# A change to a kernel

A Trainium2 kernel in Tile for eight cores. Each change is traced through the code before it is run; then its result is given, and at the end why.

## The reference

~~~python
import math
import jax, jax.numpy as jnp
from jax import lax
import numpy as np
D_MODEL = 2048
BATCH = 1
SEQ = 256
DEPTH = 1
CHUNK = 64
EPS = 1e-6
ATTN_WIDTH = D_MODEL // 2
HEAD_DIM = 64
N_Q_HEADS = ATTN_WIDTH // HEAD_DIM
N_KV_HEADS = max(1, N_Q_HEADS // 8)
Q_PER_KV = N_Q_HEADS // N_KV_HEADS
WINDOW = 128
WINDOW_CHUNKS = max(1, WINDOW // CHUNK)
KEY_BLOCK = WINDOW_CHUNKS * CHUNK
RET_WIDTH = D_MODEL - ATTN_WIDTH
RET_HEAD_DIM = 256
N_RET_HEADS = RET_WIDTH // RET_HEAD_DIM
D_FF = 4 * D_MODEL
KV_WIDTH = N_KV_HEADS * HEAD_DIM
IN_COLS = ATTN_WIDTH + 2 * KV_WIDTH + 4 * RET_WIDTH
N_MOD = 6
kernel_name = "hybrid_swa_sink_retention_block"
def _alibi_slopes(n_heads):
    return np.array([2.0 ** (-8.0 * (h + 1) / n_heads) for h in range(n_heads)], dtype=np.float32)
def _retention_log_gammas(n_heads):
    return np.log(1.0 - 2.0 ** (-5.0 - np.arange(n_heads, dtype=np.float64))).astype(np.float32)
def rmsnorm(x, g):
    xf = x.astype(jnp.float32)
    y = xf * lax.rsqrt(jnp.mean(xf * xf, axis=-1, keepdims=True) + EPS)
    return (y * g.astype(jnp.float32)).astype(x.dtype)
def modulate(h, shift, scale):
    return h * (1.0 + scale[:, None, :]) + shift[:, None, :]
def _band(t, n_chunks):
    parts = []
    for w in range(WINDOW_CHUNKS - 1, -1, -1):
        shifted = jnp.pad(t, ((0, 0), (w, 0), (0, 0), (0, 0), (0, 0)))[:, :n_chunks]
        parts.append(shifted)
    return jnp.concatenate(parts, axis=2)
def sliding_window_attention(q, k, v, sinks):
    b, t = q.shape[0], q.shape[1]
    n_chunks = t // CHUNK
    qc = q.reshape(b, n_chunks, CHUNK, N_KV_HEADS, Q_PER_KV, HEAD_DIM)
    kb = _band(k.reshape(b, n_chunks, CHUNK, N_KV_HEADS, HEAD_DIM), n_chunks)
    vb = _band(v.reshape(b, n_chunks, CHUNK, N_KV_HEADS, HEAD_DIM), n_chunks)
    scores = jnp.einsum('bcqhgd,bckhd->bchgqk', qc, kb).astype(jnp.float32) * (HEAD_DIM ** -0.5)
    q_pos = (WINDOW_CHUNKS - 1) * CHUNK + np.arange(CHUNK)
    k_pos = np.arange(KEY_BLOCK)
    dist = jnp.asarray(np.abs(q_pos[:, None] - k_pos[None, :]).astype(np.float32))
    slopes = jnp.asarray(_alibi_slopes(N_Q_HEADS)).reshape(N_KV_HEADS, Q_PER_KV)
    scores = scores - slopes[:, :, None, None] * dist
    key_chunk = jnp.arange(n_chunks)[:, None] - (WINDOW_CHUNKS - 1) + jnp.asarray(k_pos // CHUNK)[None, :]
    valid = (key_chunk >= 0)[None, :, None, None, None, :]
    scores = jnp.where(valid, scores, jnp.float32(-1e30))
    s = sinks.astype(jnp.float32).reshape(N_KV_HEADS, Q_PER_KV)[None, None, :, :, None, None]
    m = jnp.maximum(jnp.max(scores, axis=-1, keepdims=True), s)
    p = jnp.exp(scores - m)
    probs = p / (jnp.sum(p, axis=-1, keepdims=True) + jnp.exp(s - m))
    out = jnp.einsum('bchgqk,bckhd->bcqhgd', probs.astype(v.dtype), vb)
    return out.reshape(b, t, N_Q_HEADS * HEAD_DIM)
def retention(q, k, v):
    b, t = q.shape[0], q.shape[1]
    n_chunks = t // CHUNK
    f32 = jnp.float32
    def to_chunks(a):
        return a.astype(f32).reshape(b, n_chunks, CHUNK, N_RET_HEADS, RET_HEAD_DIM).transpose(1, 0, 3, 2, 4)
    qc, kc, vc = to_chunks(q), to_chunks(k) * (RET_HEAD_DIM ** -0.5), to_chunks(v)
    log_g = jnp.asarray(_retention_log_gammas(N_RET_HEADS))
    idx = jnp.arange(CHUNK, dtype=f32)
    intra_decay = jnp.exp(log_g[:, None, None] * jnp.abs(idx[:, None] - idx[None, :]))
    cross_decay = jnp.exp(log_g[:, None] * (idx + 1.0))
    state_decay = jnp.exp(log_g[:, None] * (CHUNK - 1.0 - idx))
    chunk_decay = jnp.exp(log_g * CHUNK)
    def step(state, xs):
        qi, ki, vi = xs
        a = jnp.einsum('bhqd,bhkd->bhqk', qi, ki) * intra_decay[None]
        o = jnp.einsum('bhqk,bhkv->bhqv', a, vi)
        o = o + jnp.einsum('bhqd,bhdv->bhqv', qi, state) * cross_decay[None, :, :, None]
        state = state * chunk_decay[None, :, None, None] + jnp.einsum(
            'bhkd,bhkv->bhdv', ki * state_decay[None, :, :, None], vi)
        return state, o
    s0 = jnp.zeros((b, N_RET_HEADS, RET_HEAD_DIM, RET_HEAD_DIM), f32)
    _, outs = lax.scan(step, s0, (qc, kc, vc))
    return outs.transpose(1, 0, 3, 2, 4).reshape(b, t, N_RET_HEADS, RET_HEAD_DIM)
def head_group_norm(y, g):
    mu = jnp.mean(y, axis=-1, keepdims=True)
    var = jnp.mean(jnp.square(y - mu), axis=-1, keepdims=True)
    yn = (y - mu) * lax.rsqrt(var + EPS)
    return yn.reshape(y.shape[0], y.shape[1], -1) * g.astype(jnp.float32)
def setup_float32(seed: int = 0) -> dict:
    key = jax.random.key(0)
    ks = jax.random.split(key, 16)
    f32 = jnp.float32
    nrm = lambda k, shape, s: jax.random.normal(k, shape, f32) * s
    return {
        "x": nrm(ks[0], (BATCH, SEQ, D_MODEL), 1.0),
        "c": nrm(ks[1], (BATCH, D_MODEL), 1.0),
        "w_ada": nrm(ks[2], (DEPTH, D_MODEL, N_MOD * D_MODEL), 0.5 * D_MODEL ** -0.5),
        "b_ada": nrm(ks[3], (DEPTH, N_MOD * D_MODEL), 0.01),
        "g_mix": 1.0 + nrm(ks[4], (DEPTH, D_MODEL), 0.02),
        "w_in": nrm(ks[5], (DEPTH, D_MODEL, IN_COLS), D_MODEL ** -0.5),
        "beta_attn": 1.0 + nrm(ks[6], (DEPTH, ATTN_WIDTH), 0.02),
        "sinks": nrm(ks[7], (DEPTH, N_Q_HEADS), 1.0),
        "g_ret": 1.0 + nrm(ks[8], (DEPTH, RET_WIDTH), 0.02),
        "w_out": nrm(ks[9], (DEPTH, D_MODEL, D_MODEL), D_MODEL ** -0.5),
        "g_ffn": 1.0 + nrm(ks[10], (DEPTH, D_MODEL), 0.02),
        "w1": nrm(ks[11], (DEPTH, D_MODEL, D_FF), D_MODEL ** -0.5),
        "w2": nrm(ks[12], (DEPTH, D_FF, D_MODEL), D_FF ** -0.5),
        "g_final": 1.0 + nrm(ks[13], (D_MODEL,), 0.02),
    }
def reference_float32(x, c, w_ada, b_ada, g_mix, w_in, beta_attn, sinks, g_ret, w_out, g_ffn, w1, w2, g_final):
    b, t, _ = x.shape
    for layer in range(DEPTH):
        mod = c @ w_ada[layer] + b_ada[layer]
        sh1, sc1, gt1, sh2, sc2, gt2 = jnp.split(mod, N_MOD, axis=-1)
        h = modulate(rmsnorm(x, g_mix[layer]), sh1, sc1)
        proj = h @ w_in[layer]
        cuts = np.cumsum([ATTN_WIDTH, KV_WIDTH, KV_WIDTH, RET_WIDTH, RET_WIDTH, RET_WIDTH])
        qa, ka, va, qr, kr, vr, gr = jnp.split(proj, cuts, axis=-1)
        ya = sliding_window_attention(
            qa.reshape(b, t, N_Q_HEADS, HEAD_DIM),
            ka.reshape(b, t, N_KV_HEADS, HEAD_DIM),
            va.reshape(b, t, N_KV_HEADS, HEAD_DIM),
            sinks[layer]) * beta_attn[layer]
        yr = retention(qr.reshape(b, t, N_RET_HEADS, RET_HEAD_DIM),
                       kr.reshape(b, t, N_RET_HEADS, RET_HEAD_DIM),
                       vr.reshape(b, t, N_RET_HEADS, RET_HEAD_DIM))
        yr = (jax.nn.silu(gr.astype(jnp.float32)) * head_group_norm(yr, g_ret[layer])).astype(x.dtype)
        y = jnp.concatenate([ya.astype(x.dtype), yr], axis=-1) @ w_out[layer]
        x = x + gt1[:, None, :] * y
        h2 = modulate(rmsnorm(x, g_ffn[layer]), sh2, sc2)
        f = jnp.square(jax.nn.relu(h2 @ w1[layer])) @ w2[layer]
        x = x + gt2[:, None, :] * f
    return rmsnorm(x, g_final)
_drawn_inputs = setup_float32
def setup_float32(seed=0):
    import zlib
    import numpy as np
    out = dict(_drawn_inputs(seed))
    spreads = {}
    factors = {'b_ada': 2.878,
     'g_mix': 5.408,
     'beta_attn': 25.723,
     'sinks': 8.0,
     'g_ret': 38.336,
     'g_ffn': 18.901,
     'g_final': 7.88}
    for name, (base, spread) in spreads.items():
        noise = np.random.default_rng([zlib.crc32(name.encode()), seed]).standard_normal(out[name].shape)
        drawn = base * np.exp(spread * noise) if base else spread * noise
        out[name] = __import__('jax').numpy.asarray(drawn.astype(out[name].dtype))
    for name, factor in factors.items():
        out[name] = (out[name] * factor).astype(out[name].dtype)
    return out
def setup_inputs():
    return {k: jnp.asarray(v).astype(jnp.bfloat16) for k, v in setup_float32(0).items()}
def reference(**inputs):
    out = reference_float32(**{k: v.astype(jnp.float32) for k, v in inputs.items()})
    return jax.tree.map(lambda v: v.astype(jnp.bfloat16), out)
~~~

## The kernel

This version passes the check below. Parts that the changes do not touch are left out, as marked.

~~~python
import numpy as np
import ml_dtypes
import concourse.bass as bass
from concourse import mybir
from concourse.kernels.custom_comms.operand import DstId, remote_transfer
from concourse.libnrt import PhysicalAddress
from concourse.replica_groups import get_dma_mask_from_physical, logical_to_physical_core_id
BF = mybir.dt.bfloat16
F32 = mybir.dt.float32
ALU = mybir.AluOpType
ACTF = mybir.ActivationFunctionType
AX = mybir.AxisListType
CORES = ("core_a", "core_b", "hbm")
EPS = 1e-6
def input_shard_spec():
    return {
        "w_out": (None, None, CORES),
        "w1": (None, None, CORES),
        "w2": (None, CORES, None),
        "g_ffn": (None, CORES),
        "g_final": (CORES,),
    }
def _slopes():
    slopes = np.array([2.0 ** (-8.0 * (h + 1) / 16) for h in range(16)], dtype=np.float32)
    return -np.repeat(slopes.reshape(8, 2), 64, axis=1).reshape(8, 128, 1)
def _decay():
    log_g = np.log(1.0 - 2.0 ** (-5.0 - np.arange(4, dtype=np.float64))).astype(np.float32)
    k = np.arange(256)[:, None]
    q = np.arange(256)[None, :]
    out = np.zeros((8, 128, 2, 128), np.float32)
    for r in range(8):
        h, p = r // 2, r % 2
        m = np.exp(log_g[h].astype(np.float64) * np.abs(q - k)) * (k // 64 <= q // 64) / 16.0
        m = m[:, 128 * p:128 * p + 128]
        out[r] = m.reshape(2, 128, 128).transpose(1, 0, 2)
    return out.astype(ml_dtypes.bfloat16)
def kernel(tc, ins, outs):
# ... lines 38 to 43 left out
    with tc.sbuf_pool(name="sb", bufs=1) as sb, tc.psum_pool(name="ps", bufs=7) as ps, tc.manual_schedule():
        def T(shape, dt, name):
            return sb.tile(shape, dt, name=name)
        def bank(dt=F32):
            return ps.tile([128, 512 if dt == F32 else 1024], dt, name="bank", tag="bank")
        def peer(arm, rank):
            phys = logical_to_physical_core_id(arm.logical - arm.logical % 8 + rank, arm.node_id_4)
            return PhysicalAddress.from_phys(phys, node_id=arm.node_id_4), get_dma_mask_from_physical(int(arm) % 128, phys)
        def arms():
            for arm in tc.SwitchCoreId([mybir.EngineType.Pool], n=256):
                yield arm, arm.logical % 8
        scratch = ps.tile([128, 512], F32, name="scratch", tag="scratch", bufs=1)
        V, S, G, P = nc.vector, nc.scalar, nc.gpsimd, nc.tensor
# ... lines 57 to 59 left out
        def rsqrt(dst, src, scale):
            S.activation(dst, src, ACTF.Ln, bias=epsc[0:dst.shape[0], :], scale=scale)
            S.activation(dst, dst, ACTF.Exp, scale=-0.5)
        busy = T([128, 512], BF, "busy")
        V.memset(busy[:], 0.0)
        def warm(n, cols=512):
            for _ in range(n):
                P.matmul(scratch[:, 0:cols], busy[:, 0:128], busy[:, 0:cols], start=True, stop=True)
        modr = T([128, 8, 2, 2], F32, "modr")
        d1 = T([128, 12, 128], BF, "d1")
        d2 = T([128, 3, 256], F32, "d2")
        ya = T([128, 8, 256], BF, "ya")
        yr = T([128, 8, 2, 128], BF, "yr")
        uu = T([128, 8, 2, 258], BF, "uu")
        ssr = T([8, 2, 256], BF, "ssr")
        fr0 = [T([128, 8, 128], BF, f"fr0{h}") for h in range(2)]
        fr1a = T([128, 8, 128], BF, "fr1a")
        fr1c = T([128, 8, 64], BF, "fr1c")
        fr1b = T([128, 8, 64], BF, "fr1b")
        gall = T([128, 8, 64], F32, "gall")
        fin = [T([128, 8, 132], F32, f"fin{t}") for t in range(2)]
        xs = T([128, 2, 2048], BF, "xs")
        ad1 = sb.tile([128, 16, 2, 256], BF, name="ad1", tag="tA")
        wi = sb.tile([128, 3, 16, 256], BF, name="wi", tag="tB")
        wo = T([128, 16, 256], BF, "wo")
        ad2a = sb.tile([128, 2, 16, 256], BF, name="ad2a", tag="tC")
        ad2b = T([128, 2, 16, 256], BF, "ad2b")
        w1 = T([128, 16, 1024], BF, "w1s")
        with tc.collective(
            replica_groups=[list(range(8))],
            shared_outs=[t[:] for t in (modr, d1, d2, ya, yr, uu, ssr, fr0[0], fr0[1], fr1a, fr1c, fr1b, gall, fin[0], fin[1])],
            sems=18,
        ) as cc:
            sems = list(cc.sems)
            queue = []
            def hold(name, *insts):
                for i_ in insts:
                    tc.add_manual_dep(named[name], i_.ins.name, mybir.DependencyInfo(mybir.DependencyClass.Sync, mybir.DependencyReason.DATA))
            named = {}
            def load(name, dst, src, depth=4):
                ins = nc.sync.dma_start(out=dst, in_=src).ins
                if len(queue) >= depth:
                    tc.add_manual_dep(ins, queue[-depth].name, mybir.DependencyInfo(mybir.DependencyClass.Sync, mybir.DependencyReason.DATA))
                if name not in ("gretb", "decay", "xo"):
                    queue.append(ins)
                named[name] = ins
            for t in range(2):
                load(f"x{t}", xs[:, t, :], x[0, 128 * t:128 * t + 128, :])
            allp = nc.partition_id()
            pid = apid = gpid = allp
            par, hd, ghd = pid % 2, pid // 2, pid // 2
            wa = w_ada[0].rearrange("(k p) (m c) -> p k m c", p=128, m=6)
            for v in (1, 0):
                for kk in range(4):
                    load(f"ad1{v}{kk}", ad1[:, 4 * kk:4 * kk + 4, v, :], wa[:, 4 * kk:4 * kk + 4, v, bass.ds(pid * 256, 256)])
            wv = w_in[0].rearrange("(k p) c -> p k c", p=128)
            offs = [1280 + par * 2048 + hd * 256, 2304 + par * 2048 + hd * 256, par * 1024 + hd * (1 - par) * 256]
            def load_wi(b):
                for kk in range(4):
                    load(f"wi{b}{kk}", wi[:, b, 4 * kk:4 * kk + 4, :], wv[:, 4 * kk:4 * kk + 4, bass.ds(offs[b], 256)])
            alibi = T([128, 448], F32, "alibi")
            decay = T([128, 2, 128], BF, "decay")
# ... lines 122 to 129 left out
            for kk in range(4):
                load(f"wo{kk}", wo[:, 4 * kk:4 * kk + 4, :], wov[:, 4 * kk:4 * kk + 4, :])
            load("gretb", gretb[:], ins["g_ret"][0:1, bass.ds(hd * 256, 256)].broadcast_to([128, 256]))
            load("decay", decay[:], decay_d[:, :, :, :].rearrange("r p a b -> r p (a b)")[bass.ds(pid, 1)].rearrange("r p (a b) -> (r p) a b", a=2))
            def load_ada(i, a=0, b=4):
                m = (2, 4, 3, 5)[i]
                for kk in range(a, b):
                    load(f"ad2{i}{kk}", (ad2a, ad2b)[i // 2][:, i % 2, 4 * kk:4 * kk + 4, :], wa[:, 4 * kk:4 * kk + 4, m, bass.ds(pid * 256, 256)])
            for i in range(3):
                load_ada(i)
            w1v = ins["w1"][0].rearrange("(r j p) c -> p j r c", j=2, p=128)
            w1j = w1[:].rearrange("p (r j) c -> p j r c", j=2)
            for i in range(4):
                for kk in range(4):
                    j, h = kk // 2, kk % 2
                    load(f"w1{i}{kk}", w1j[:, j, 4 * h:4 * h + 4, 256 * i:256 * i + 256], w1v[:, j, 4 * h:4 * h + 4, 256 * i:256 * i + 256])
            rows = T([48, 128], BF, "rows")
            rows2 = T([16, 128], BF, "rows2")
            ident32 = T([128, 128], F32, "ident32")
# ... lines 149 to 154 left out
            for m in range(2):
                S.dma_start(out=rows[32 + 2 * m:34 + 2 * m, :], in_=bt[m, bass.ds(apid, 1), :].rearrange("r (j q) -> (r j) q", j=2))
            S.dma_start(out=rows[16:32, :], in_=ins["g_mix"][0].rearrange("(k p) -> k p", p=128))
            gfinb = T([128, 256], BF, "gfinb")
            sink = T([128, 1], BF, "sink")
            bias5 = T([128, 256], BF, "bias5")
            G.memset(bias5[:], 0.0)
            G.dma_start(out=bias5[0:1, :], in_=ins["b_ada"][0:1, bass.ds(gpid * 256 + 5 * 2048, 256)])
            for i, m in enumerate((2, 4, 3)):
                G.dma_start(out=rows2[2 * i:2 * i + 2, :], in_=bt[m, bass.ds(gpid, 1), :].rearrange("r (j q) -> (r j) q", j=2))
            G.tensor_copy(xo[:, 0, :], xs[:, 0, bass.ds(gpid * 256, 256)])
            G.dma_start(out=rows2[8:10, :], in_=ins["g_ffn"][0].rearrange("(j q) -> j q", j=2))
            G.dma_start(out=rows2[10:11, :], in_=ins["beta_attn"][0:1, bass.ds(gpid * 128, 128)])
            for s in range(2):
                G.dma_start(out=sink[64 * s:64 * s + 64, :], in_=ins["sinks"][0:1, bass.ds(gpid * 2 + s, 1)].broadcast_to([64, 1]))
            G.tensor_copy(xo[:, 1, :], xs[:, 1, bass.ds(gpid * 256, 256)])
            G.dma_start(out=nsl[:], in_=slope_d[:, :, :][bass.ds(gpid, 1)].rearrange("r p a -> (r p) a"))
            for s in range(2):
                for c0, n, base, step in ((0, 1, 0, 64), (64, 2, 64, -64), (192, 2, 0, 64), (320, 2, 64, -64)):
                    G.iota(alibi[64 * s:64 * s + 64, c0:c0 + 64 * n], [[step, n], [-1, 64]], base=base, channel_multiplier=1, allow_small_or_imprecise_dtypes=True)
            ss = T([128, 4], F32, "ss")
            rs1 = T([128, 2], F32, "rs1")
# ... lines 177 to 180 left out
            def squares(t):
                jv = jvs[t]
                S.activation(jv[:, 0:1280], xs[:, t, 0:1280], ACTF.Square, accum_out=ss[:, 2 * t:2 * t + 1])
                V.scalar_tensor_tensor(jv[:, 1280:2048], xs[:, t, 1280:2048], 1.0, xs[:, t, 1280:2048], ALU.mult, ALU.mult, accum_out=ss[:, 2 * t + 1:2 * t + 2])
            def invrms(t):
                V.tensor_tensor(ss[:, 2 * t:2 * t + 1], ss[:, 2 * t:2 * t + 1], ss[:, 2 * t + 1:2 * t + 2], ALU.add)
                rsqrt(rs1[:, t:t + 1], ss[:, 2 * t:2 * t + 1], 1.0 / 2048)
            def flip(t, k0=0, k1=16):
                for k in range(k0, k1):
                    P.transpose(xt[k // 4][:, (k % 4) * 256 + 128 * t:(k % 4) * 256 + 128 * t + 128], xn[:, t, 128 * k:128 * k + 128], ident[:])
# ... lines 191 to 193 left out
            V.tensor_copy(ident32[:], ident[:])
            V.tensor_scalar(xn[:, 0, :], xs[:, 0, :], rs1[:, 0:1], None, ALU.mult)
            rt = bank(BF)
            P.transpose(rt[:, 0:48], rows[:], ident[0:48, 0:48])
# ... lines 198 to 208 left out
            def gemv(dst, w, k0, k1, first, last):
                for k in range(k0, k1):
                    for j in range(2):
                        last_ = P.matmul(dst[:, j:j + 1], w[:, k, 128 * j:128 * j + 128], colc[:, k:k + 1], start=(first and k == k0 and j == 0), stop=(last and k == k1 - 1), skip_group_check=True)
                return last_
            mp = bank()
            def mod1(v, kk):
                return gemv(mp[:, 2 * v:2 * v + 2], ad1[:, :, v, :], 4 * kk, 4 * kk + 4, v == 1 and kk == 0, kk == 3)
# ... lines 217 to 229 left out
            inc = cc.remote_dma_broadcast_einops(modr[:].rearrange("p r v j -> p r (v j)"), modc[:], remote_sem=sems[0], repeat="R p f -> S p R f")
            cc.wait_inc(sems[0], inc, acquire=[modr[:]])
            gsc = T([128, 8, 2], F32, "gsc")
            V.scalar_tensor_tensor(gsc[:], modr[:, :, 1, :], 1.0, colc[:, 16:32].rearrange("p (r j) -> p r j", j=2), ALU.add, ALU.mult)
# ... lines 234 to 241 left out
            s1 = sb.tile([128, 8, 128], BF, name="s1", tag="tE")
            s2 = sb.tile([128, 2, 256], F32, name="s2", tag="tD")
            def pair_send(sem, make):
                for arm, me in arms():
                    out_ = []
                    for e in range(2):
                        pa, mask = peer(arm, me - me % 2 + e)
                        dst, src = make(me % 2, e)
                        out_.append(remote_transfer(dst_ids=[DstId(rid=pa.rid, pnc=pa.pnc)], dma_engine_mask=mask & (0xFF if e == 0 else 0xFF00), remote_sem=sem.sem, src=src, dst=dst))
                    cc.remote_dma_fused(out_)
            def project(pj, b, k0, k1):
                for k in korder[k0:k1]:
                    for m in range(2):
                        last_ = P.matmul(pj[m][:, 0:256], wi[:, b, k, 128 * m:128 * m + 128], ht[:, k, :], start=(k == 0), stop=(k == 15))
                return last_
            def evac(pj, b):
                for d, eng in ((0, V.tensor_copy), (1, S.copy)):
                    eng(s1[:, 4 * b:4 * b + 4, :].rearrange("p (t d) f -> p t d f", d=2)[:, :, d], pj[d][:, 0:256].rearrange("p (t f) -> p t f", t=2))
# ... lines 260 to 267 left out
            pair_send(sems[1], lambda q, e: (d1[:, 8:12, :], s1[:, 0:4, :]) if q else (d1[:, 0:2, :], s1[:, 2 * e:2 * e + 2, :]))
            cc.wait_inc(sems[2], 16, acquire=[d2[:]])
            kp = bank()
            P.matmul(kp[:, 0:256], pick[:], d2[:, 1, :], start=True, stop=True)
# ... lines 272 to 295 left out
            project(pj1, 1, 4, 12)
            cc.wait_inc(sems[1], 16, acquire=[d1[:, 0:2, :], d1[:, 8:12, :]])
            vt = bank(BF)
            for t in range(2):
# ... lines 300 to 318 left out
            V.tensor_copy(col2[:], rt2[:, 0:16])
            V.tensor_tensor(rsum[:], rsum[:], es[:], ALU.add)
            V.reciprocal(rsum[:], rsum[:])
            warm(2)
            pt = bank(BF)
            for c, (o, n) in enumerate(segs):
                V.tensor_scalar(pr[:, o:o + n], pr[:, o:o + n], rsum[:, c:c + 1], None, ALU.mult)
            for c, (o, n) in enumerate(segs):
                P.transpose(pt[0:n, 128 * c:128 * c + 128], pr[:, o:o + n], ident[:])
# ... lines 328 to 331 left out
            def mod2(i):
                gemv(ap[:, 2 * i:2 * i + 2], (ad2a, ad2b)[i // 2][:, i % 2], 0, 16, i == 0, True)
            mod2(0)
            cc.wait_inc(sems[13], 16, acquire=[d1[:, 2:8, :]])
            gt = bank(BF)
            for d in range(2):
# ... lines 338 to 343 left out
            for c in range(4):
                n = 64 if c == 0 else 128
                vi = (0, 0, 2, 1)[c]
                for a in range(2):
                    P.matmul(yp[64 * a:64 * a + 64, 64 * c:64 * c + 64], vas[0:n, vi, :], pts[0:n, c, 64 * a:64 * a + 64], start=True, stop=True)
            thg = sb.tile([128, 2, 256], F32, name="thg", tag="tF")
            th, gate = thg[:, 0, :], thg[:, 1, :]
# ... lines 351 to 353 left out
            V.tensor_scalar(th, gx, -87.0, None, ALU.max)
            V.tensor_tensor(sm[:], st[:, 0:256].rearrange("p (a b) -> p a b", a=2), decay[:], ALU.mult)
            S.activation(th, th, ACTF.Exp, scale=-1.0)
            S.activation(yas[:], yp[:, 0:256], ACTF.Copy, scale=col2[:, 10:11])
            inc_a = cc.remote_dma_broadcast_einops(ya[:], yas[:], remote_sem=sems[4], repeat="R p f -> S p R f")
            S.activation(th, th, ACTF.Ln, bias=1.0)
            S.activation(th, th, ACTF.Exp, scale=-1.0)
            op = bank()
            for t in range(2):
                P.matmul(op[:, 0:256], sm[:, t, :], vv[:, t, :], start=(t == 0), stop=(t == 1))
            V.tensor_tensor(gate, gx, gretb[:], ALU.mult)
            bn = T([128, 6], F32, "bn")
            mv = T([128, 2], F32, "mv")
            rr = T([128, 1], F32, "rr")
            b_ = V.bn_stats(bn[:], op[:, 0:256])
            hold("ad222", b_)
            V.bn_aggr(mv[:], bn[:])
            rsqrt(rr[:], mv[:, 1:2], 1.0)
            V.scalar_tensor_tensor(gate, op[:, 0:256], mv[:, 0:1], gate, ALU.subtract, ALU.mult)
            yro = T([128, 256], BF, "yro")
            V.scalar_tensor_tensor(yro[:], gate, rr[:], th, ALU.mult, ALU.mult)
            warm(5)
            yt = bank(BF)
            for d in range(2):
                P.transpose(yt[:, 128 * d:128 * d + 128], yro[:, 128 * d:128 * d + 128], ident[:])
            yrs = T([128, 2, 128], BF, "yrs")
            hold("ad223", S.copy(yrs[:].rearrange("p a b -> p (a b)"), yt[:, 0:256]))
            inc = cc.remote_dma_broadcast_einops(yr[:], yrs[:], remote_sem=sems[3], repeat="R p d f -> S p R d f")
            mod2(1)
            xtp = bank(BF)
            for j in range(2):
                for t in range(2):
                    P.transpose(xtp[:, 256 * j + 128 * t:256 * j + 128 * t + 128], xo[:, t, 128 * j:128 * j + 128], ident[:])
            S.preload_act_table_set("abs_reciprocal_sqrt_and_small")
            xto = T([128, 2, 256], BF, "xto")
            S.copy(xto[:].rearrange("p a b -> p (a b)"), xtp[:, 0:512])
            wp = [bank(), bank()]
            cc.wait_inc(sems[4], inc_a, acquire=[ya[:]])
            for j in range(2):
                for k in range(8):
                    P.matmul(wp[j][:, 0:256], wo[:, k, 128 * j:128 * j + 128], ya[:, k, :], start=(k == 0), stop=False, skip_group_check=True)
            mod = T([128, 6], F32, "mod")
            V.tensor_tensor(mod[:, 0:4], ap[:, 0:4], col2[:, 0:4], ALU.add)
            a2 = T([128, 2], F32, "a2")
            V.scalar_tensor_tensor(a2[:], mod[:, 2:4], 1.0, col2[:, 8:10], ALU.add, ALU.mult)
            ma = T([128, 2], F32, "ma")
            V.tensor_tensor(ma[:], mod[:, 0:2], a2[:], ALU.mult)
            xa = T([128, 2, 256], F32, "xa")
            for j in range(2):
                V.tensor_scalar(xa[:, j, :], xto[:, j, :], a2[:, j:j + 1], None, ALU.mult)
            sh2 = T([128, 2, 1], BF, "sh2")
            us = T([128, 2, 256], BF, "us")
            x2 = sb.tile([128, 2, 256], F32, name="x2", tag="tD")
            sq = T([128, 2, 256], BF, "sq")
            cc.wait_inc(sems[3], inc, acquire=[yr[:]])
            incs = []
            for j in range(2):
                if j:
                    mod2(2)
                    V.tensor_tensor(sh2[:].rearrange("p j o -> p (j o)"), ap[:, 4:6], col2[:, 4:6], ALU.add)
                    inc_s = cc.remote_dma_broadcast_einops(uu[:, :, :, 256:257], sh2[:], remote_sem=sems[14], repeat="R p j f -> S p R j f")
                for n in range(8):
                    h, d = n // 2, n % 2
                    P.matmul(wp[j][:, 0:256], wo[:, 8 + n, 128 * j:128 * j + 128], yr[:, 2 * h:2 * h + 2, d, :], start=False, stop=(n == 7), skip_group_check=True)
                u_ = V.scalar_tensor_tensor(us[:, j, 0:256], wp[j][:, 0:256], ma[:, j:j + 1], xa[:, j, :], ALU.mult, ALU.add)
                V.scalar_tensor_tensor(x2[:, j, :], wp[j][:, 0:256], mod[:, j:j + 1], xto[:, j, :], ALU.mult, ALU.add)
                S.activation(sq[:, j, :], x2[:, j, :], ACTF.Square)
                hold(f"w10{2 + j}", u_)
                incs.append(cc.remote_dma_broadcast_einops(uu[:, :, j, 0:256], us[:, j, :], remote_sem=sems[5 + j], repeat="R p f -> S p R f"))
            sp2 = bank()
            x2p = bank()
            def squares(j):
                for t in range(2):
                    P.transpose(x2p[:, 256 * t + 128 * j:256 * t + 128 * j + 128], x2[:, j, 128 * t:128 * t + 128], ident32[:])
                P.matmul(sp2[0:1, 0:256], onesb[:, 0:1], sq[:, j, :], start=(j == 0), stop=(j == 1))
            squares(0)
            w2t = [sb.tile([128, 4, 2048], BF, name=f"w2{i}", tag=("tA", "tC")[i]) for i in range(2)]
            w2v = ins["w2"][0].rearrange("(k p) c -> p k c", p=128)
            for k in range(8):
                if k == 2:
                    load_ada(3, 0, 2)
                for kk in range(2):
                    load(f"w2{k}{kk}", w2t[k // 4][:, k % 4, 1024 * kk:1024 * kk + 1024], w2v[:, k, 1024 * kk:1024 * kk + 1024])
            load_ada(3, 2, 4)
            nc.sync.dma_start(out=gfinb[:], in_=ins["g_final"][:].rearrange("(o f) -> o f", o=1).broadcast_to([128, 256]))
            late = sb.tile([128, 12288], BF, name="late", tag="tB")
            rb = T([128, 256], F32, "rb")
            ft = late[:, 8192:10240].rearrange("p (m f) -> p m f", m=8)
            cc.wait_inc(sems[14], inc_s, acquire=[uu[:, :, :, 256:257]])
            cc.wait_inc(sems[5], incs[0], acquire=[uu[:, :, 0, 0:256]])
            hps = {}
            fo = T([128, 2, 132], F32, "fo")
            G.memset(fo[:], 0.0)
            def up(m, j, r0=0, r1=8):
                if j == 0 and r0 == 0:
                    hps[m] = bank()
                n = 257
                for r in range(r0, r1):
                    P.matmul(hps[m][:, 0:n], w1[:, 2 * r + j, 128 * m:128 * m + 128], uu[:, r, j, 0:n], start=(j == 0 and r == 0), stop=(j == 1 and r == 7), skip_group_check=True)
            def act(m):
                hp = hps[m]
                z = sb.tile([128, 256], F32, name="z", bufs=2)
                rl = sb.tile([128, 256], BF, name="rl", bufs=2)
                bb = sb.tile([128, 1], F32, name="bb", bufs=2)
                S.copy(bb[:], hp[:, 256:257])
                V.tensor_tensor(z[:], hp[:, 0:256], rb[:], ALU.mult)
                S.activation(rl[:], z[:], ACTF.Relu, bias=bb[:])
                V.tensor_tensor(ft[:, m, :], rl[:], rl[:], ALU.mult)
            up(0, 0)
            up(1, 0)
            squares(1)
            ssl = T([1, 2, 256], BF, "ssl")
            V.tensor_copy(ssl[:, 0, :], sp2[0:1, 0:256])
            V.tensor_tensor(ssl[:, 1, :], sp2[0:1, 0:256], ssl[:, 0, :], ALU.subtract)
            inc = cc.remote_dma_broadcast_einops(ssr[:].rearrange("r a f -> r (a f)"), ssl[:].rearrange("r a f -> r (a f)"), remote_sem=sems[7], repeat="R p f -> S (R p) f")
            x2t = sb.tile([128, 2, 256], F32, name="x2t", tag="tE")
            S.copy(x2t[:].rearrange("p a b -> p (a b)"), x2p[:])
            cc.wait_inc(sems[6], incs[1], acquire=[uu[:, :, 1, 0:256]])
            for h in range(2):
                up(0, 1, 4 * h, 4 * h + 4)
                up(1, 1, 4 * h, 4 * h + 4)
            for m in range(2, 8, 2):
                up(m, 0)
                up(m + 1, 0)
                if m == 2:
                    cc.wait_inc(sems[7], inc, acquire=[ssr[:]])
                    rp = bank()
                    for a in range(2):
                        P.matmul(rp[:, 0:256], onesb[0:8, :], ssr[:, a, :], start=(a == 0), stop=(a == 1))
                    S.activation(rb[:], rp[:, 0:256], ACTF.Abs_reciprocal_sqrt, bias=epsc[:], scale=1.0 / 2048)
                    act(0)
                    act(1)
                up(m, 1)
                act(m)
                up(m + 1, 1)
                act(m + 1)
            fs0 = [late[:, 1024 * h:1024 * h + 1024].rearrange("p (s f) -> p s f", s=8) for h in range(2)]
            fs1a = late[:, 2048:3072].rearrange("p (s f) -> p s f", s=8)
# ... lines 492 to 494 left out
            dp = {}
            def down(t, g, k0=0, k1=8):
                if k0 == 0:
                    dp[t, g] = bank()
                for k in range(k0, k1):
                    P.matmul(dp[t, g][:], ft[:, k, 128 * t:128 * t + 128], w2c[k // 4][:, k % 4, g], start=(k == 0), stop=(k == 7))
            def take(t, g, eng, s0=0, s1_=8):
                dst = fs0[g // 2][:, :, 64 * (g % 2):64 * (g % 2) + 64] if t == 0 else fs1a[:, :, 64 * g:64 * g + 64] if g < 2 else (fs1c, fs1b)[g - 2]
                eng(dst[:, s0:s1_], dp[t, g][:].rearrange("p (s f) -> p s f", s=8)[:, s0:s1_])
            def swap(dst, src, sem):
                i_ = cc.remote_dma_broadcast_einops(dst[:], src, remote_sem=sem, rearrange="R p S f -> S p R f")
                cc.wait_inc(sem, i_, acquire=[dst[:]])
            gacc = sb.tile([128, 2, 256], F32, name="gacc", tag="tF")
            g2h = T([128, 256], BF, "g2h")
            for k in range(8):
                V.scalar_tensor_tensor(gacc[:, k % 2, :], ad2b[:, 1, k, :], colf[:, k:k + 1], bias5[:] if k == 0 else busy[:, 0:256] if k == 1 else gacc[:, k % 2, :], ALU.mult, ALU.add)
            V.tensor_tensor(g2h[:], gacc[:, 0, :], gacc[:, 1, :], ALU.add)
            for u in ((0, 0), (0, 1), (0, 2), (0, 3), (1, 0)):
                dp[u] = bank()
            for k in range(8):
                if k == 7:
                    down(1, 1, 0, 1)
                for g in range(4):
                    P.matmul(dp[0, g][:], ft[:, k, 0:128], w2c[k // 4][:, k % 4, g], start=(k == 0), stop=(k == 7))
                P.matmul(dp[1, 0][:], ft[:, k, 128:256], w2c[k // 4][:, k % 4, 0], start=(k == 0), stop=(k == 7))
            for g in range(4):
                take(0, g, V.tensor_copy if g % 2 else S.copy)
                if g % 2:
                    swap(fr0[g // 2], fs0[g // 2], sems[8 if g == 1 else 16])
            fob = fo[:].bitcast(BF)
            jk2 = T([128, 256], BF, "jk2")
            gt2b = T([128, 256], F32, "gt2b")
            fsum = late[:, 10240:12288].bitcast(F32).rearrange("p (r f) -> p r f", r=4)
            def close(*parts):
                pgs = [sb.tile([128, 128], F32, name="pg", bufs=3) for _ in parts]
                for pg, (src, t, c0, c1, acc) in zip(pgs, parts):
                    V.tensor_tensor(pg[:, 0:c1 - c0], src, gt2b[:, c0:c1], ALU.mult)
                for pg, (src, t, c0, c1, acc) in zip(pgs, parts):
                    V.tensor_tensor(x2t[:, t, c0:c1], pg[:, 0:c1 - c0], x2t[:, t, c0:c1], ALU.add)
                    S.activation(jk2[:, 0:c1 - c0], x2t[:, t, c0:c1], ACTF.Square, accum_out=acc)
                for pg, (src, t, c0, c1, acc) in zip(pgs, parts):
                    V.tensor_tensor(fob[:, t, c0:c1], x2t[:, t, c0:c1], gfinb[:, c0:c1], ALU.mult)
            def fold(fr_, base=None):
                fp = bank()
                n = fr_.shape[2]
                if base is not None:
                    P.matmul(fp[:, 0:n], ident32[:], base, start=True, stop=False)
                for r in range(8):
                    P.matmul(fp[:, 0:n], ident[:], fr_[:, r, :], start=(r == 0 and base is None), stop=(r == 7))
                return fp[:, 0:n]
            def gather(t, w0, w1_, sem):
                return cc.remote_dma_broadcast_einops(fin[t][:, :, w0:w1_], fo[:, t, w0:w1_], remote_sem=sem, repeat="R p f -> S p R f")
            take(1, 0, S.copy)
            down(1, 1, 1, 4)
            gcol = bank()
            gemv(gcol[:, 0:2], ad2b[:, 1], 8, 16, True, True)
            g2c = T([128, 2], BF, "g2c")
            V.tensor_copy(g2c[:], gcol[:, 0:2])
            down(1, 1, 4, 8)
            gbp = bank()
            P.matmul(gbp[:, 0:256], onesb[:], g2h[:], start=True, stop=False, skip_group_check=True)
            for j in range(2):
                P.matmul(gbp[:, 128 * j:128 * j + 128], g2c[:, j:j + 1].broadcast_to([128, 128]), ident[:], start=False, stop=True, skip_group_check=True)
            take(1, 1, S.copy)
            S.copy(gt2b[:], gbp[:, 0:256])
            swap(fr1a, fs1a, sems[9])
            lastc = slice(192, 256)
            inc_a = cc.remote_dma_broadcast_einops(gall[:], gt2b[:, lastc], remote_sem=sems[17], repeat="R p f -> S p R f")
            halves = [slice(0, 128), slice(128, 256)]
            pgs = [sb.tile([128, 128], F32, name="pg", bufs=3) for _ in range(2)]
            def step(h, n):
                f_, c_ = fsum[:, :, halves[h]], halves[h]
                if n == 0:
                    V.tensor_tensor(f_, fr0[h][:, 0:4, :], fr0[h][:, 4:8, :], ALU.add)
                elif n == 1:
                    V.tensor_tensor(f_[:, 0:2], f_[:, 0:2], f_[:, 2:4], ALU.add)
                elif n == 2:
                    V.tensor_tensor(f_[:, 0], f_[:, 0], f_[:, 1], ALU.add)
                elif n == 3:
                    V.tensor_tensor(pgs[h][:], f_[:, 0], gt2b[:, c_], ALU.mult)
                elif n == 4:
                    V.tensor_tensor(x2t[:, 0, c_], pgs[h][:], x2t[:, 0, c_], ALU.add)
                elif n == 5:
                    V.tensor_tensor(fob[:, 0, c_], x2t[:, 0, c_], gfinb[:, c_], ALU.mult)
            def square(h):
                S.activation(jk2[:, halves[h]], x2t[:, 0, halves[h]], ACTF.Square, accum_out=fo[:, 0, 128 + h:129 + h])
# ... lines 581 to 584 left out
            fs_ = fsum[:, :, 0:128]
            V.tensor_tensor(fs_, fr1a[:, 0:4, :], fr1a[:, 4:8, :], ALU.add)
            V.tensor_tensor(fs_[:, 0:2], fs_[:, 0:2], fs_[:, 2:4], ALU.add)
            down(1, 2)
            take(1, 2, S.copy)
            swap(fr1c, fs1c, sems[15])
            square(0)
            square(1)
            inc_f[0] += gather(0, 64, 132, sems[11])
            cc.wait_inc(sems[17], inc_a, acquire=[gall[:]])
            dph = [bank(), bank()]
            def last(u, s0, s1_):
                n = 64 * (s1_ - s0)
                for k in range(8):
                    P.matmul(dph[u][:, 0:n], ft[:, k, 128:256], w2c[k // 4][:, k % 4, 3, s0:s1_], start=(k == 0), stop=(k == 7))
                V.tensor_tensor(fs1b[:, s0:s1_], dph[u][:, 0:n].rearrange("p (s f) -> p s f", f=64), gall[:, s0:s1_], ALU.mult)
            last(0, 0, 6)
            last(1, 6, 8)
# ... lines 603 to 606 left out
            def total(t):
                cc.wait_inc(sems[11 + t], inc_f[t], acquire=[fin[t][:]])
                if t:
                    V.tensor_reduce(tot[:, t:t + 1], fin[t][:, :, 128:132], AX.XY, ALU.add)
                else:
                    S.activation(junk[:].rearrange("p (r f) -> p r f", r=8), fin[t][:, :, 128:132], ACTF.Copy, accum_out=tot[:, t:t + 1])
                S.activation(tot[:, t:t + 1], tot[:, t:t + 1], ACTF.Abs_reciprocal_sqrt, bias=epsc[:], scale=1.0 / 2048)
            def scale(t, chunks, store):
                finb = fin[t][:].bitcast(BF)
                for r0, r1, eng in chunks:
                    o_ = ob[:, t, 256 * r0:256 * r1].rearrange("p (r f) -> p r f", f=256)
                    i_ = finb[:, r0:r1, 0:256]
                    if eng is S:
                        S.activation(o_, i_, ACTF.Copy, scale=tot[:, t:t + 1])
                    else:
                        eng.tensor_scalar(o_, i_, tot[:, t:t + 1], None, ALU.mult)
                for r0, r1, eng in store:
                    eng.dma_start(out=out[0, 128 * t:128 * t + 128, 256 * r0:256 * r1], in_=ob[:, t, 256 * r0:256 * r1])
# ... lines 625 to 639 left out
~~~

## The check

Each version is built for the chip and then run in the instruction-level simulator with its race detector on. The run must end, and the outputs must be finite and agree with the reference within bounds. A version can fail by a data race, a semaphore race, a deadlock, NaN or inf, wrong values, a read of memory that it has not written, or a refusal by the build. The simulator fills memory that was never written with NaN and refuses most reads of bytes that still belong to an earlier tile. Tile gives a tile its slot at its first write; tiles of one tag take their slots in the order in which the code first writes them, while other ready work may be reordered; a deadlock over slots is found when the kernel is built.

## Change 1, to the kernel above

~~~diff
--- before.py
+++ after.py
@@ -71,7 +71,7 @@
         ya = T([128, 8, 256], BF, "ya")
         yr = T([128, 8, 2, 128], BF, "yr")
         uu = T([128, 8, 2, 258], BF, "uu")
-        ssr = T([8, 2, 256], BF, "ssr")
+        ssr = T([16, 256], BF, "ssr")
         fr0 = [T([128, 8, 128], BF, f"fr0{h}") for h in range(2)]
         fr1a = T([128, 8, 128], BF, "fr1a")
         fr1c = T([128, 8, 64], BF, "fr1c")
@@ -88,7 +88,7 @@
         with tc.collective(
             replica_groups=[list(range(8))],
             shared_outs=[t[:] for t in (modr, d1, d2, ya, yr, uu, ssr, fr0[0], fr0[1], fr1a, fr1c, fr1b, gall, fin[0], fin[1])],
-            sems=18,
+            sems=20,
         ) as cc:
             sems = list(cc.sems)
             queue = []
@@ -136,7 +136,9 @@
                 for kk in range(a, b):
                     load(f"ad2{i}{kk}", (ad2a, ad2b)[i // 2][:, i % 2, 4 * kk:4 * kk + 4, :], wa[:, 4 * kk:4 * kk + 4, m, bass.ds(pid * 256, 256)])
             for i in range(3):
-                load_ada(i)
+                load_ada(i, 0, 3 if i == 2 else 4)
+            for q in range(2):
+                load(f"ad22{3 + q}", ad2b[:, 0, 12 + 2 * q:14 + 2 * q, :], wa[:, 12 + 2 * q:14 + 2 * q, 3, bass.ds(pid * 256, 256)])
             w1v = ins["w1"][0].rearrange("(r j p) c -> p j r c", j=2, p=128)
             w1j = w1[:].rearrange("p (r j) c -> p j r c", j=2)
             for i in range(4):
@@ -377,7 +379,7 @@
             for d in range(2):
                 P.transpose(yt[:, 128 * d:128 * d + 128], yro[:, 128 * d:128 * d + 128], ident[:])
             yrs = T([128, 2, 128], BF, "yrs")
-            hold("ad223", S.copy(yrs[:].rearrange("p a b -> p (a b)"), yt[:, 0:256]))
+            hold("ad224", S.copy(yrs[:].rearrange("p a b -> p (a b)"), yt[:, 0:256]))
             inc = cc.remote_dma_broadcast_einops(yr[:], yrs[:], remote_sem=sems[3], repeat="R p d f -> S p R d f")
             mod2(1)
             xtp = bank(BF)
@@ -412,14 +414,17 @@
                     mod2(2)
                     V.tensor_tensor(sh2[:].rearrange("p j o -> p (j o)"), ap[:, 4:6], col2[:, 4:6], ALU.add)
                     inc_s = cc.remote_dma_broadcast_einops(uu[:, :, :, 256:257], sh2[:], remote_sem=sems[14], repeat="R p j f -> S p R j f")
-                for n in range(8):
-                    h, d = n // 2, n % 2
-                    P.matmul(wp[j][:, 0:256], wo[:, 8 + n, 128 * j:128 * j + 128], yr[:, 2 * h:2 * h + 2, d, :], start=False, stop=(n == 7), skip_group_check=True)
-                u_ = V.scalar_tensor_tensor(us[:, j, 0:256], wp[j][:, 0:256], ma[:, j:j + 1], xa[:, j, :], ALU.mult, ALU.add)
+                for t in range(2):
+                    c_ = slice(128 * t, 128 * t + 128)
+                    for n in range(8):
+                        h, d = n // 2, n % 2
+                        P.matmul(wp[j][:, c_], wo[:, 8 + n, 128 * j:128 * j + 128], yr[:, 2 * h + t, d, :], start=False, stop=(n == 7), skip_group_check=True)
+                    u_ = V.scalar_tensor_tensor(us[:, j, c_], wp[j][:, c_], ma[:, j:j + 1], xa[:, j, c_], ALU.mult, ALU.add)
+                    if t != j:
+                        hold(f"w10{2 + j}", u_)
+                    incs.append(cc.remote_dma_broadcast_einops(uu[:, :, j, c_], us[:, j, c_], remote_sem=sems[(5, 18, 6, 19)[2 * j + t]], repeat="R p f -> S p R f"))
                 V.scalar_tensor_tensor(x2[:, j, :], wp[j][:, 0:256], mod[:, j:j + 1], xto[:, j, :], ALU.mult, ALU.add)
                 S.activation(sq[:, j, :], x2[:, j, :], ACTF.Square)
-                hold(f"w10{2 + j}", u_)
-                incs.append(cc.remote_dma_broadcast_einops(uu[:, :, j, 0:256], us[:, j, :], remote_sem=sems[5 + j], repeat="R p f -> S p R f"))
             sp2 = bank()
             x2p = bank()
             def squares(j):
@@ -439,17 +444,15 @@
             late = sb.tile([128, 12288], BF, name="late", tag="tB")
             rb = T([128, 256], F32, "rb")
             ft = late[:, 8192:10240].rearrange("p (m f) -> p m f", m=8)
-            cc.wait_inc(sems[14], inc_s, acquire=[uu[:, :, :, 256:257]])
-            cc.wait_inc(sems[5], incs[0], acquire=[uu[:, :, 0, 0:256]])
+            cc.wait_inc(sems[5], incs[0], acquire=[uu[:, :, 0, 0:128]])
             hps = {}
             fo = T([128, 2, 132], F32, "fo")
             G.memset(fo[:], 0.0)
-            def up(m, j, r0=0, r1=8):
-                if j == 0 and r0 == 0:
+            def up(m, j, r0=0, r1=8, c0=0, c1=257):
+                if j == 0 and r0 == 0 and c0 == 0:
                     hps[m] = bank()
-                n = 257
                 for r in range(r0, r1):
-                    P.matmul(hps[m][:, 0:n], w1[:, 2 * r + j, 128 * m:128 * m + 128], uu[:, r, j, 0:n], start=(j == 0 and r == 0), stop=(j == 1 and r == 7), skip_group_check=True)
+                    P.matmul(hps[m][:, c0:c1], w1[:, 2 * r + j, 128 * m:128 * m + 128], uu[:, r, j, c0:c1], start=(j == 0 and r == 0), stop=(j == 1 and r == 7), skip_group_check=True)
             def act(m):
                 hp = hps[m]
                 z = sb.tile([128, 256], F32, name="z", bufs=2)
@@ -459,27 +462,36 @@
                 V.tensor_tensor(z[:], hp[:, 0:256], rb[:], ALU.mult)
                 S.activation(rl[:], z[:], ACTF.Relu, bias=bb[:])
                 V.tensor_tensor(ft[:, m, :], rl[:], rl[:], ALU.mult)
-            up(0, 0)
-            up(1, 0)
+            up(0, 0, c1=128)
+            up(1, 0, c1=128)
+            cc.wait_inc(sems[18], incs[1], acquire=[uu[:, :, 0, 128:256]])
+            cc.wait_inc(sems[14], inc_s, acquire=[uu[:, :, :, 256:257]])
+            up(0, 0, c0=128)
+            up(1, 0, c0=128)
             squares(1)
             ssl = T([1, 2, 256], BF, "ssl")
             V.tensor_copy(ssl[:, 0, :], sp2[0:1, 0:256])
             V.tensor_tensor(ssl[:, 1, :], sp2[0:1, 0:256], ssl[:, 0, :], ALU.subtract)
-            inc = cc.remote_dma_broadcast_einops(ssr[:].rearrange("r a f -> r (a f)"), ssl[:].rearrange("r a f -> r (a f)"), remote_sem=sems[7], repeat="R p f -> S (R p) f")
+            inc = 0
+            for a in range(2):
+                inc += cc.remote_dma_broadcast_einops(ssr[8 * a:8 * a + 8, :], ssl[:, a, :], remote_sem=sems[7], repeat="R p f -> S (R p) f")
             x2t = sb.tile([128, 2, 256], F32, name="x2t", tag="tE")
             S.copy(x2t[:].rearrange("p a b -> p (a b)"), x2p[:])
-            cc.wait_inc(sems[6], incs[1], acquire=[uu[:, :, 1, 0:256]])
-            for h in range(2):
-                up(0, 1, 4 * h, 4 * h + 4)
-                up(1, 1, 4 * h, 4 * h + 4)
+            cc.wait_inc(sems[6], incs[2], acquire=[uu[:, :, 1, 0:128]])
+            up(0, 1, 0, 4, c1=128)
+            up(1, 1, 0, 4, c1=128)
+            cc.wait_inc(sems[19], incs[3], acquire=[uu[:, :, 1, 128:256]])
+            up(0, 1, 0, 4, c0=128)
+            up(1, 1, 0, 4, c0=128)
+            up(0, 1, 4, 8)
+            up(1, 1, 4, 8)
             for m in range(2, 8, 2):
                 up(m, 0)
                 up(m + 1, 0)
                 if m == 2:
                     cc.wait_inc(sems[7], inc, acquire=[ssr[:]])
                     rp = bank()
-                    for a in range(2):
-                        P.matmul(rp[:, 0:256], onesb[0:8, :], ssr[:, a, :], start=(a == 0), stop=(a == 1))
+                    P.matmul(rp[:, 0:256], onesb[0:16, :], ssr[:], start=True, stop=True)
                     S.activation(rb[:], rp[:, 0:256], ACTF.Abs_reciprocal_sqrt, bias=epsc[:], scale=1.0 / 2048)
                     act(0)
                     act(1)
@@ -512,8 +524,10 @@
             for u in ((0, 0), (0, 1), (0, 2), (0, 3), (1, 0)):
                 dp[u] = bank()
             for k in range(8):
-                if k == 7:
+                if k == 6:
                     down(1, 1, 0, 1)
+                elif k == 7:
+                    down(1, 1, 1, 4)
                 for g in range(4):
                     P.matmul(dp[0, g][:], ft[:, k, 0:128], w2c[k // 4][:, k % 4, g], start=(k == 0), stop=(k == 7))
                 P.matmul(dp[1, 0][:], ft[:, k, 128:256], w2c[k // 4][:, k % 4, 0], start=(k == 0), stop=(k == 7))
@@ -545,7 +559,6 @@
             def gather(t, w0, w1_, sem):
                 return cc.remote_dma_broadcast_einops(fin[t][:, :, w0:w1_], fo[:, t, w0:w1_], remote_sem=sem, repeat="R p f -> S p R f")
             take(1, 0, S.copy)
-            down(1, 1, 1, 4)
             gcol = bank()
             gemv(gcol[:, 0:2], ad2b[:, 1], 8, 16, True, True)
             g2c = T([128, 2], BF, "g2c")
~~~

### Trace

1. Hunks in order.
 - `ssr` goes from [8, 2, 256] to [16, 256]; same dtype.
 - `sems` 18 to 20.
 - `load_ada(2)` stops at kk = 3; two half loads, `ad223` and `ad224`, fill k rows 12:14 and 14:16 of `ad2b[:, 0]`.
 - The hold on the `yrs` copy moves from `ad223` to `ad224`.
 - The `yr` half of the output projection is split by t into column halves of `wp[j]`; each half of `us` is sent on its own semaphore (5, 18, 6, 19).
 - The early waits: only `sems[5]` comes first, for `uu[:, :, 0, 0:128]`. `up` gains `c0`, `c1`.
 - `up(0, 0)` and `up(1, 0)` are split in two by columns; waits on 18 and 14 stand between.
 - `ssl` goes out as two broadcasts on `sems[7]`.
 - j = 1 of m = 0, 1 is split by columns for r 0:4, whole for r 4:8.
 - One K = 16 matmul replaces two K = 8 ones into `rp`.
 - `down(1, 1, ...)` pieces move to k = 6 and k = 7; the later `down(1, 1, 1, 4)` is removed.

2. `ssr` and its senders. Does each row get written before `onesb[0:16, :]` meets it? For a = 0 the destination is `ssr[0:8, :]`, for a = 1 `ssr[8:16, :]`, each [8, 256] from a [1, 256] source on every one of eight ranks. Rows 0..7 hold the high parts, 8..15 the residues. `inc` is the sum of both returns, and `wait_inc(sems[7], inc, acquire=[ssr[:]])` needs the full total, so neither broadcast alone meets it. The K = 16 sum equals the two former K = 8 sums. `onesb[:]` is used elsewhere as a 128-partition operand, so rows 0:16 are in range.

3. Loads. `load_ada(2, 0, 3)` gives `ad220`, `ad221`, `ad222`; then q = 0 gives `ad223` (rows 12:14) and q = 1 `ad224` (rows 14:16). All 16 k rows of `ad2b[:, 0]` are covered. `hold("ad222", b_)` and `hold("ad224", ...)` find their names. Can the chain cycle? `ad224` waits for the `yrs` copy, which needs the retention output; `mod2(2)`, the reader of `ad2b[:, 0]`, is issued on TensorE after the transposes feeding that copy. No loop there. Each load waits for the fourth previous queue entry, one entry further shifted, always an earlier load.

4. The holds on `w102` and `w103`. With `if t != j`, j = 0 holds at t = 1 and j = 1 holds at t = 0, so each name is held once. The held `u_` for j = 1, t = 0 needs `mod2(2)` on the TensorE queue ahead of it, which needs `ad224`, loaded before any w1 piece. Nothing before that `u_` reads `w103`. Closed by load order.

5. Split of `wp[j]`. The ya matmuls open with `start=(k == 0)` over columns 0:256, so all 256 columns carry set bits. The yr matmuls use `start=False` on 0:128, then 128:256; they add. `yr[:, 2 * h + t, d, :]` is [128, 128], matching the old layout where `2h:2h+2` ran over t. VectorE reads the t = 0 half while TensorE may be ready for t = 1 in the same bank: Tile orders two engines on one bank within one tensor. Values and order hold.

6. Semaphores for `uu`. The index `2 * j + t` gives 5, 18, 6, 19, and `incs` is appended as (0,0), (0,1), (1,0), (1,1). The waits are 5 with `incs[0]`, 18 with `incs[1]`, 6 with `incs[2]`, 19 with `incs[3]`; the acquired slices are the ones sent. `sems=20` makes indices 18 and 19 exist. Column 256 is acquired by the `sems[14]` wait before the first read, `up(0, 0, c0=128)`, which reads 128:257. Each read therefore follows its wait.

7. PSUM in `up(0, 0, c1=128)`. First call: j = 0, r0 = 0, c0 = 0, so `hps[0] = bank()`. r = 0: `start=(j == 0 and r == 0)` is True; the bank's bits clear and columns 0:128 are written. r = 1..7 add. Columns 0:128 now hold the j = 0 partial sum with bits set. The same happens in `hps[1]`.

8. `up(0, 0, c0=128)`. The allocation test `c0 == 0` fails, so the same bank is used. r = 0: the start expression does not mention c0, so it is True again, with output columns 128:257. What happens to columns 0:128? The Trainium skill's PSUM page states that a start matmul clears the written bits over the whole 2 KiB bank on the quadrants written, whichever bytes it writes. Output is 128 partitions, so all four quadrants clear. Data in 0:128 stays, bits there are now zero. r = 1..7 add in 128:257.

9. Is there anything before the next write to 0:128 that sets those bits again? `squares(1)` writes `x2p` and `sp2`, other banks. Then `up(0, 1, 0, 4, c1=128)`: r = 0 has j = 1, so start is False, on columns 0:128 whose bits are clear. The same page says such a matmul overwrites and sets the bit. The j = 0 sum of eight products is lost there. r = 1..3 add, then `up(0, 1, 4, 8)` adds r = 4..7 over 0:257. Final: columns 0:128 hold only the j = 1 half of the contraction; columns 128:257 hold both halves, because their bits stayed set after step 8. `hps[1]` goes the same way.

10. Does anything raise an error or hide this? `skip_group_check=True` is on the matmul, so the group check does not object. `act(0)` and `act(1)` read columns 0:256, multiply by `rb`, apply Relu with the bias from column 256 (whole), and square. The result in `ft[:, 0:2, 0:128]` is finite but comes from half the products: two of eight hidden blocks on every core, for tokens 0..127. For m = 2..7, `up(m, 0)` is called once with 0:257, so one start each, and they are right.

11. Size of the error. A pre-activation missing eight of sixteen 128-deep terms is a different random value, not a rounding. A quarter of the hidden units for half the tokens enter `down` squared, through `gt2` into `x2t` and the output. That is not a matter of bf16 rounding.

12. `down` moves. `dp[1, 1]` is taken at k = 6 as the sixth bank after `hps[6]`, `hps[7]` and five dp banks would fill seven; it waits for `hps[6]`, released by `act(6)`, whose matmuls were issued earlier. No cycle. Pieces 0:1, 1:4 and 4:8 cover k = 0..7 once, start at k = 0, stop at k = 7, in its own bank.

13. Weighing. Loads, semaphores, holds, `ssr` and bank allocation check out on the printed lines. The second start in `hps[0]` and `hps[1]` is certain on every schedule, since TensorE writes in program order, and nothing flags it at build. The forecast is a run that ends with finite outputs that disagree with the reference, strongest in rows 0..127.

Verdict before the run: it gives wrong values (chance of passing: 4 in 100).

### Result

The version gave wrong values.

~~~text
AssertionError: relative error 2.749650e-01 > 2e-2
assert 0.27496500494374815 < 0.02
~~~

## Trying a fix

Steps 7 to 9 already find this fault. The relative error 2.749650e-01 against 2e-2 fits the loss they trace: `up(0, 0, c0=128)` and `up(1, 0, c0=128)` start a second time in `hps[0]` and `hps[1]`, through `start=(j == 0 and r == 0)`. The start must be confined to the call at `c0 == 0`.

~~~diff
--- before.py
+++ after.py
@@ -453,5 +453,5 @@
                     hps[m] = bank()
                 for r in range(r0, r1):
-                    P.matmul(hps[m][:, c0:c1], w1[:, 2 * r + j, 128 * m:128 * m + 128], uu[:, r, j, c0:c1], start=(j == 0 and r == 0), stop=(j == 1 and r == 7), skip_group_check=True)
+                    P.matmul(hps[m][:, c0:c1], w1[:, 2 * r + j, 128 * m:128 * m + 128], uu[:, r, j, c0:c1], start=(j == 0 and r == 0 and c0 == 0), stop=(j == 1 and r == 7), skip_group_check=True)
             def act(m):
                 hp = hps[m]
~~~

The first start clears the bits of the whole bank, so the r = 0 matmul on columns 128:257 finds them clear and overwrites, while columns 0:128 keep their bits and the j = 1 products add. Calls over the full width behave as before. No count, tile or semaphore changes. The remaining risk is a fault in the split sends or moved loads that the wrong values hid. Chance of passing: 90 in 100.

The patched version passed the check.

The pass confirms that one start in each of `hps[0]` and `hps[1]` is enough to bring the outputs within bounds. The patch cures the fault, adds no order and gives up no part of the change. The `ssr` rows, the moved loads and the moved `down` pieces passed only together, so none is proven alone; the patched version was not run on a chip.

## Why change 1 failed

The Trainium skill's PSUM page decides the case: a first matmul clears the written bits, not the data, over the whole 2 KiB bank on the quadrants it writes, and a later matmul without that flag overwrites where the bit is clear. Before the change, one start over columns 0:257 per bank protected these lines. A chip would be harmed too, without an error, because the page states the rule as measured on trn2.

The trace in hindsight. The forecast was right, and steps 8 and 9 decided it. The recount agrees with steps 9 and 10 on the share lost: 8 of 16 products, in 2 of 8 hidden blocks, for tokens 0..127. The patched version keeps the `ssr` rows, the load chain, the holds, the four `uu` semaphores and the moved `down` pieces and passes, which agrees with steps 2 to 6. Step 12 counted banks past left-out lines, and the pass shows no deadlock there. No second fault showed.

To carry over. When column groups share one PSUM bank and the same quadrants, check that no matmul with the start flag is issued while another group there already holds a partial sum and still has an accumulating matmul to come: on trn2 that start clears the written bits of the whole bank on its quadrants, and the other group's next matmul overwrites its partial sum. A start after the other columns have had their last matmul does no harm, as in the `yp` matmuls that take `start=True, stop=True`.
